# A change to a kernel

A Trainium2 kernel in raw Bass. Each change is traced through the code before it is run; then its result is given, and at the end why.

## The inputs

From the reference program:

~~~python
D_MODEL = 1024
BATCH = 1
SEQ = 256
DEPTH = 2
CHUNK = 64
Q_BLOCK = 128
N_A_LAYERS = DEPTH // 2
N_B_LAYERS = DEPTH - N_A_LAYERS
CONV_WIDTH = 31
N_HEADS = 8
QK_NOPE_DIM = 128
QK_ROPE_DIM = 64
QK_DIM = QK_NOPE_DIM + QK_ROPE_DIM
V_HEAD_DIM = 128
KV_LORA_RANK = D_MODEL // 4
Q_LORA_RANK = 3 * KV_LORA_RANK // 2
ROPE_THETA = 10000.0
SOFTMAX_SCALE = QK_DIM ** -0.5
N_GROUPS = 4
EXPERTS_PER_GROUP = 8
N_EXPERTS = N_GROUPS * EXPERTS_PER_GROUP
TOP_K_IN_GROUP = 2
D_EXPERT = D_MODEL // 2
EPS = 1e-6
MASK_VALUE = -1e30
kernel_name = "conv_mla_yoco_hier_moe_block"
_drawn_inputs = setup_inputs
def setup_inputs(seed: int = 0) -> dict:
    key = jax.random.key(seed)
    ks = iter(jax.random.split(key, 40))
    def nrm(shape, scale):
        return jax.random.normal(next(ks), shape, jnp.float32) * scale
    def gain(shape):
        return 1.0 + nrm(shape, 0.05)
    D, NA, NB, L = D_MODEL, N_A_LAYERS, N_B_LAYERS, DEPTH
    x = nrm((BATCH, SEQ, D), 1.0)
    offsets = jax.random.randint(next(ks), (BATCH, 1), 0, 64) * CHUNK
    positions = (jnp.arange(SEQ, dtype=jnp.int32)[None, :] + offsets).astype(jnp.int32)
    return {
        "x": x,
        "positions": positions,
        "a_norm_g": gain((NA, D)),
        "a_pw1_w": nrm((NA, D, 2 * D), D ** -0.5),
        "a_pw1_b": nrm((NA, 2 * D), 0.01),
        "a_dw_w": nrm((NA, CONV_WIDTH, D), CONV_WIDTH ** -0.5),
        "a_dw_b": nrm((NA, D), 0.01),
        "a_ln_g": gain((NA, D)),
        "a_ln_b": nrm((NA, D), 0.01),
        "a_pw2_w": nrm((NA, D, D), D ** -0.5),
        "a_pw2_b": nrm((NA, D), 0.01),
        "kv_norm_g": gain((D,)),
        "w_dkv": nrm((D, KV_LORA_RANK), D ** -0.5),
        "kv_latent_g": gain((KV_LORA_RANK,)),
        "w_kr": nrm((D, QK_ROPE_DIM), D ** -0.5),
        "w_ukv": nrm((KV_LORA_RANK, N_HEADS * (QK_NOPE_DIM + V_HEAD_DIM)), KV_LORA_RANK ** -0.5),
        "k_norm_g": gain((QK_DIM,)),
        "b_norm_g": gain((NB, D)),
        "w_dq": nrm((NB, D, Q_LORA_RANK), D ** -0.5),
        "q_latent_g": gain((NB, Q_LORA_RANK)),
        "w_uq": nrm((NB, Q_LORA_RANK, N_HEADS * QK_DIM), Q_LORA_RANK ** -0.5),
        "q_norm_g": gain((NB, QK_DIM)),
        "w_o": nrm((NB, N_HEADS * V_HEAD_DIM, D), (N_HEADS * V_HEAD_DIM) ** -0.5),
        "ffn_norm_g": gain((L, D)),
        "w_group": nrm((L, D, N_GROUPS), D ** -0.5),
        "b_group": nrm((L, N_GROUPS), 0.01),
        "w_router": nrm((L, D, N_EXPERTS), D ** -0.5),
        "b_router": nrm((L, N_EXPERTS), 0.01),
        "w_gate_up": nrm((L, N_EXPERTS, D, 2 * D_EXPERT), D ** -0.5),
        "w_down": nrm((L, N_EXPERTS, D_EXPERT, D), D_EXPERT ** -0.5),
    }
def setup_inputs(seed=0):
    import zlib
    import numpy as np
    out = dict(_drawn_inputs(seed))
    spreads = {}
    factors = {'a_pw1_b': 4.057,
     'a_ln_b': 4.956,
     'a_pw2_b': 2.751,
     'kv_latent_g': 2.836,
     'k_norm_g': 4.324,
     'b_norm_g': 3.982,
     'q_latent_g': 3.818,
     'q_norm_g': 3.104,
     'b_group': 3.074,
     'b_router': 3.521}
    for name, (base, spread) in spreads.items():
        noise = np.random.default_rng([zlib.crc32(name.encode()), seed]).standard_normal(out[name].shape)
        drawn = base * np.exp(spread * noise) if base else spread * noise
        out[name] = jnp.asarray(drawn.astype(out[name].dtype))
    for name, factor in factors.items():
        out[name] = (out[name] * factor).astype(out[name].dtype)
    return out
~~~

## The kernel

This version passes the check below. Parts that the changes do not touch are left out, as marked.

~~~python
from contextlib import ExitStack
import numpy as np
import concourse.bass as bass
from concourse import mybir
ALU = mybir.AluOpType
ACT = mybir.ActivationFunctionType
F32 = mybir.dt.float32
F32R = mybir.dt.float32r
I32 = mybir.dt.int32
AX_X = mybir.AxisListType.X
P = 128
EPS = 1e-6
NEG = 1e30
CAP = 64
# ... lines 15 to 17 left out
GROUPS = 4
SPLIT = 5
def trunk_kernel(nc: bass.Bass, a, out):
    _, S, D = a["x"].shape
    L, NE, _, FF2 = a["w_gate_up"].shape
    F = FF2 // 2
    TT = S // P
    KD = D // P
    KF = F // P
# ... lines 27 to 30 left out
    ROPE = a["w_kr"].shape[1]
    HR = ROPE // 2
    QK = a["k_norm_g"].shape[0]
    NOPE = QK - ROPE
# ... lines 35 to 37 left out
    NR = GROUPS + NE
    PASSES = -(-S // CAP)
    PAIRS = NE // 2
    HALF = 512
    assert TT == 2 and D == 2 * HALF and NOPE == P and DV == P and PAIR == P and KF * P == F and NE == 32
    with ExitStack() as ctx:
        def sb(name, shape, dt=F32):
            return ctx.enter_context(nc.sbuf_tensor(name, shape, dt))
        def sem(name):
            return ctx.enter_context(nc.semaphore(name))
        bank = [ctx.enter_context(nc.psum_tensor(f"bank{i}", [P, HALF], F32)) for i in range(8)]
# ... lines 49 to 64 left out
        xn = sb("xn", [P, TT, D])
        xT = sb("xT", [P, KD, S])
        NC_ = PASSES * NE + 2
        ident = sb("ident", [P, P])
        upto = sb("upto", [P, P])
        ones = sb("ones", [P, P])
# ... lines 71 to 78 left out
        wr = sb("wr", [P, L, KD, NR])
        br = sb("br", [P, L, NR])
        qk_gr = sb("qk_gr", [P, 2, ROPE])
        mask = sb("mask", [P, S])
        inv_freq = sb("inv_freq", [P, HR])
        pos_i = sb("pos_i", [P, TT], I32)
# ... lines 85 to 93 left out
        gex = sb("gex", [P, TT, GROUPS])
        gsm = sb("gsm", [P, TT])
        gw = sb("gw", [P, TT])
# ... lines 97 to 100 left out
        oh1 = sb("oh1", [P, TT, NE])
        oh2 = sb("oh2", [P, TT, NE])
# ... lines 103 to 105 left out
        w1 = sb("w1", [P, TT])
        w2 = sb("w2", [P, TT])
        picked = sb("picked", [P, TT, NE])
        slot = sb("slot", [P, TT, NC_])
        gate = sb("gate", [P, TT, NC_])
        cmx = sb("cmx", [P, 4])
        npairs_i = sb("npairs_i", [P, 1], I32)
        gate_c = sb("gate_c", [P, 1])
# ... lines 114 to 124 left out
        with ExitStack() as sparse:
            def moe_sb(name, shape, dt=F32):
                return sparse.enter_context(nc.sbuf_tensor(name, shape, dt))
            x_hi, x_lo = moe_sb("x_hi", [P, TT, D], F32R), moe_sb("x_lo", [P, TT, D], F32R)
# ... lines 129 to 132 left out
            pickT = moe_sb("pickT", [P, S], F32R)
# ... lines 134 to 138 left out
        sil = xT_flat[:, n_hid:n_hid + KF * CAP].rearrange("p (k c) -> p k c", k=KF)
# ... lines 140 to 161 left out
        pw2_b_row = view(7168, D)
# ... lines 163 to 165 left out
        krh = view(5120, TT, H, ROPE)
        qrr = view(6144, TT, H, ROPE)
# ... lines 168 to 179 left out
        cn = xn[:, 0, :]
        ckv_n = xn[:, 0, 0:TT * RKV].rearrange("p (t c) -> p t c", t=TT)
        cq_n = xn[:, 1, 0:TT * RQ].rearrange("p (t c) -> p t c", t=TT)
        kr_raw = xn[:, 0, 512:512 + TT * ROPE].rearrange("p (t c) -> p t c", t=TT)
        kr_rot = xn[:, 0, 640:640 + TT * ROPE].rearrange("p (t c) -> p t c", t=TT)
        sq_tmp = xT2[:, 0:6, :].rearrange("p a b -> p (a b)")
        rot_tmp = [view(13312 + i * 512, TT, H, HR) for i in range(4)]
# ... lines 187 to 190 left out
        for name, ap, n in (
# ... lines 192 to 195 left out
            ("k_gn", a["k_norm_g"][0:NOPE], 1), ("q_gn", a["q_norm_g"][0][0:NOPE], 1),
# ... lines 197 to 203 left out
        def over(ap, n):
            return ap.unsqueeze(2).to_broadcast([P, ap.shape[1], n])
# ... lines 206 to 209 left out
        def head_block(n):
# ... lines 211 to 213 left out
            return (dst[0:ROPE if rot else P, 4 * hg:4 * hg + 4, t * P:(t + 1) * P], rot,
# ... lines 215 to 223 left out
        x_in, w_pw1 = sem("x_in"), [sem(f"w_pw1_{i}") for i in range(KD)]
        w_pw2 = sem("w_pw2")
        rows_in, small_in, small2_in = sem("rows_in"), sem("small_in"), sem("small2_in")
        zeroed, const_ready = sem("zeroed"), sem("const_ready")
        cols_tr, cols_ready = sem("cols_tr"), sem("cols_ready")
        dve_step = sem("dve_step")
        rn_ready = sem("rn_ready")
        ssq, rms_ready, xn_ready, tr_done, xT_ready = sem("ssq"), sem("rms_ready"), sem("xn_ready"), sem("tr_done"), sem("xT_ready")
        h_ready = [sem(f"h_ready{i}") for i in range(5)]
        xT2_ready = sem("xT2_ready")
        pw1_done, sg_ready, u_ready, u_zero = sem("pw1_done"), sem("sg_ready"), sem("u_ready"), sem("u_zero")
        tap_done, diag_ready, pe_conv_done = sem("tap_done"), sem("diag_ready"), sem("pe_conv_done")
        conv_done, mean_done, diff_ready = sem("conv_done"), sem("mean_done"), sem("diff_ready")
        sq_ready, var_done, lstd_ready, dn_ready = sem("sq_ready"), sem("var_done"), sem("lstd_ready"), sem("dn_ready")
        c_ready, pw2_done, hb_ready = sem("c_ready"), sem("pw2_done"), sem("hb_ready")
# ... lines 239 to 244 stand in the diff
                "unit_in0", "unit_in1", "unit_in2", "unit_in3", "unit_in4", "unit_in5",
                "chunk_free", "hi_ready", "lo_ready", "pick_ready", "pw_ready", "g_done", "xg_ready", "xtr_done", "xhi_ready",
                "xs_ready", "u_ready", "sum_done", "silu_done", "hid_ready", "down_done", "pair_done", "y_ready",
                "back_done", "pickT_ready", "y_hi_ready", "s_done", "s_added")})
        w_c, w_uq, w_ukv, w_o = sem("w_c"), sem("w_uq"), sem("w_ukv"), sem("w_o")
        ang_ready, trig = sem("ang_ready"), sem("trig")
        c_done, csq, crms_ready, cn_ready = sem("c_done"), sem("csq"), sem("crms_ready"), sem("cn_ready")
        ctr_done, cT_ready = sem("ctr_done"), sem("cT_ready")
        kvmm_done, kv_evac, qmm_done, q_evac = sem("kvmm_done"), sem("kv_evac"), sem("qmm_done"), sem("q_evac")
        kr_ready = sem("kr_ready")
        kss_ready, krms_ready, k_ready = sem("kss_ready"), sem("krms_ready"), sem("k_ready")
        qss_ready, qrms_ready, q_ready = sem("qss_ready"), sem("qrms_ready"), sem("q_ready")
        hd_tr, hd_dve, hd_act = sem("hd_tr"), sem("hd_dve"), sem("hd_act")
        sc_done, smax_ready, exp_done, p_ready = sem("sc_done"), sem("smax_ready"), sem("exp_done"), sem("p_ready")
        ptr_done, pT_dve, pT_act = sem("ptr_done"), sem("pT_dve"), sem("pT_act")
        o_done, o_dve, o_act, wo_done = sem("o_done"), sem("o_dve"), sem("o_act"), sem("wo_done")
        out_done = sem("out_done")
        block = ctx.enter_context(nc.Block())
        @block.sync
        def _(sp):
# ... lines 265 to 267 left out
            for i in range(KD):
                c0 = (i % 2) * D + (i // 2) * 2 * P
# ... lines 270 to 276 left out
            def experts(l, first):
# ... lines 278 to 281 left out
                sp.wait_ge(npairs_ready, l + 1)
                n_pairs = sp.value_load(npairs_i[0:1, 0:1], min_val=PAIRS, max_val=PAIRS * PASSES)
                with sp.Fori(1, n_pairs) as it:
                    ex = (it % PAIRS) * 2
                    for u in range(6):
                        if u == 2:
                            sp.wait_ge(e["down_done"], it)
                        elif u == 5:
                            sp.wait_ge(e["pair_done"], it + 1)
# ... lines 291 to 293 left out
                return n_pairs
# ... lines 295 to 299 left out
            sp.dma_start(gain, a["ffn_norm_g"][0:1].to_broadcast([P, D])).then_inc(gain_in, 16)
# ... lines 301 to 303 left out
            sp.dma_start(w_dkvr_sb[:, :, RKV:RKV + ROPE], a["w_kr"].rearrange("(k p) c -> p k c", p=P)).then_inc(w_c, 16)
# ... lines 305 to 308 left out
            sp.wait_ge(E[0]["pair_done"], n0 + 1)
            sp.dma_start(w_o_sb, a["w_o"][0].rearrange("(k p) c -> p k c", p=P)).then_inc(w_o, 16)
            def first_after_attention(u):
                if u == 0:
                    sp.wait_ge(qmm_done, 6)
                    sp.wait_ge(kvmm_done, 8)
                    sp.dma_start(gain, a["ffn_norm_g"][1:2].to_broadcast([P, D])).then_inc(gain_in, 16)
# ... lines 316 to 325 left out
        def _(pool):
            nc.gpsimd.memset(ident[:, :], 0.0).then_inc(zeroed, 1)
            nc.gpsimd.memset(upto[:, :], 1.0).then_inc(zeroed, 1)
            nc.gpsimd.memset(mask[:, :], 0.0).then_inc(zeroed, 1)
# ... lines 330 to 333 left out
            nc.gpsimd.affine_select(out=upto[:, :], in_=upto[:, :], compare_op=ALU.is_ge, fill=0.0, base=0,
                                    pattern=[[1, P]], channel_multiplier=-1).then_inc(const_ready, 1)
            nc.gpsimd.memset(mask[0:CHUNK, S - CHUNK:S], -NEG).then_inc(const_ready, 1)
            nc.gpsimd.memset(ones[:, :], 1.0).then_inc(const_ready, 1)
            nc.gpsimd.memset(mean_w[:, :], 1.0 / D).then_inc(const_ready, 1)
            nc.gpsimd.memset(eps_c[:, :], EPS).then_inc(const_ready, 1)
            nc.gpsimd.memset(slot[:, :, :], -1.0).then_inc(const_ready, 1)
            nc.gpsimd.memset(gate[:, :, :], 0.0).then_inc(const_ready, 1)
            nc.gpsimd.iota(iota_i[:, :], pattern=[[1, CAP]], base=0, channel_multiplier=0).then_inc(const_ready, 1)
            for half in range(2):
                nc.gpsimd.affine_select(out=both[:, :], in_=both[:, :], compare_op=ALU.not_equal, fill=1.0, base=-half * CAP,
                                        pattern=[[-1, CAP]], channel_multiplier=1).then_inc(const_ready, 1)
                pool.wait_ge(const_ready, 10 + half)
            nc.gpsimd.memset(u_sb[:, :, 0:PAD], 0.0).then_inc(u_zero, 1)
            pool.wait_ge(small_in, 16)
            pool.wait_ge(xn_ready, 2)
            for t in range(TT):
                nc.gpsimd.tensor_tensor(h[:, t, :], h[:, t, :], pw2_b_row, ALU.add).then_inc(hb_ready, 1)
        @block.scalar
        def _(act):
# ... lines 354 to 369 stand in the diff
                        act.wait_ge(x_in, 16)
                        act.wait_ge(const_ready, 11)
                    else:
                        act.wait_ge(h_ready[i], 2 * t + 2)
                    nc.scalar.activation(xn[:, t, :], h[:, t, :], ACT.Square,
                                         accum_out=ss[:, t:t + 1]).then_inc(ssq, 1)
# ... lines 376 to 381 stand in the diff
            act.wait_ge(cols_ready, 1)
            diags = iter(range(N_PE * CW))
            for m in range(KD):
                act.wait_ge(pw1_done, m + 1)
                if m >= 2:
# ... lines 387 to 397 left out
            act.wait_ge(var_done, 1)
            nc.scalar.activation(std_t, bank[1][:, 0:S], ACT.Sqrt, bias=eps_c[:, :]).then_inc(lstd_ready, 1)
            for m in range(KD):
                act.wait_ge(dn_ready, m + 1)
                nc.scalar.activation(cv[:, m, :], cv[:, m, :], ACT.Silu, scale=col("ln_g", m), bias=col("ln_b", m)).then_inc(c_ready, 1)
# ... lines 403 to 417 stand in the diff
                            act.wait_ge(e[f"unit_in{c // 4 + c // 8}"], 16 * it + 16)
                        if c % 8 >= SPLIT:
                            act.wait_ge(e["chunk_free"], 16 * it + 8 + c - SPLIT + 1)
                        elif c % 8 < 8 - SPLIT:
                            act.wait_ge(e["chunk_free"], 16 * it + c + SPLIT + 1)
                        nc.scalar.copy(w_hi[:, c % 8 % SPLIT, :], raw[:, raw_at(c), :]).then_inc(e["hi_ready"], 1)
                def out_of(banks, dst, wait, n, done):
                    act.wait_ge(e[wait], n)
                    nc.scalar.copy(dst[:, 0:HALF], bank[banks][:, :])
                    nc.scalar.copy(dst[:, HALF:D], bank[banks + 1][:, :]).then_inc(e[done], 1)
                def gated_high(n):
                    act.wait_ge(e["pair_done"], n)
                    act.wait_ge(e["pickT_ready"], n)
                    for b in range(2):
                        ins = nc.scalar.activation(y_hi[:, b * HALF:(b + 1) * HALF], bank[2 + b][:, :], ACT.Copy, scale=gate_c[:, :])
                    ins.then_inc(e["y_hi_ready"], 1)
                def silu(n):
                    act.wait_ge(e["sum_done"], n)
                    nc.scalar.activation(sil[:, :, :], bank[0][:, 0:KF * CAP].rearrange("p (k c) -> p k c", k=KF),
                                         ACT.Silu).then_inc(e["silu_done"], 1)
                def tokens_high(n):
                    act.wait_ge(e["xtr_done"], n)
                    for b in range(2):
# ... lines 441 to 451 stand in the diff
                    high(it, 8, 10)
                    silu(2 * it + 1)
                    act.wait_ge(e["back_done"], it + 1)
                    nc.scalar.copy(gate_c[:, :], bank[1][:, S:S + 1])
                    nc.scalar.copy(pickT[:, :], bank[1][:, 0:S]).then_inc(e["pickT_ready"], 1)
                    high(it, 10, 16)
                    out_of(0, u_rows, "chunk_free", 16 * it + 24, "u_ready")
# ... lines 459 to 464 stand in the diff
            for b in range(4):
                act.wait_ge(xT_ready, 8 + b + 1)
                t, kh = b // 2, b % 2
                for j in range(4):
                    k = 4 * kh + j
# ... lines 470 to 479 left out
            for t in range(TT):
# ... lines 481 to 483 left out
                nc.scalar.activation(sc_junk(4 + t, ROPE), bank[4 + t][:, RKV:RKV + ROPE], ACT.Square, scale=rn[:, t:t + 1],
# ... lines 485 to 487 left out
            for t in range(TT):
                act.wait_ge(q_evac, 3 * t + 3)
                for hh in range(H):
                    i = t * H + hh
                    nc.scalar.activation(arena[:, 9216 + i * QK:9216 + (i + 1) * QK], q_h[:, t, hh, :], ACT.Square,
                                         accum_out=ss_h[:, 1, i:i + 1]).then_inc(qss_ready, 1)
            act.wait_ge(qss_ready, TT * H)
            nc.scalar.activation(r_h[:, 1, :], ss_h[:, 1, :], ACT.Sqrt, scale=1.0 / QK, bias=eps_c[:, :]).then_inc(qrms_ready, 1)
            act.wait_ge(kr_ready, 1)
            for t in range(TT):
                for ch in range(4):
                    act.wait_ge(kvmm_done, 4 * t + ch + 1)
                    src = bank[4 + ch][:, :].rearrange("p (h w d) -> p h w d", h=2, w=2)
                    for w in range(2):
                        i = t * H + 2 * ch + w
                        nc.scalar.activation(arena[:, 9216 + i * NOPE:9216 + (i + 1) * NOPE], src[:, w, 0, :], ACT.Square,
                                             accum_out=ss_h[:, 0, i:i + 1]).then_inc(kss_ready, 1)
                    nc.scalar.copy(k_tok[:, t, 2 * ch:2 * ch + 2, :], src[:, :, 0, :])
                    nc.scalar.copy(v_tok[:, t, 2 * ch:2 * ch + 2, :], src[:, :, 1, :]).then_inc(kv_evac, 1)
                act.wait_ge(kss_ready, (t + 1) * H)
                nc.scalar.activation(r_h[:, 0, t * H:(t + 1) * H], ss_h[:, 0, t * H:(t + 1) * H], ACT.Sqrt, scale=1.0 / QK,
                                     bias=ss_kr[:, t:t + 1]).then_inc(krms_ready, 1)
            for n in range(1, 16, 2):
                act.wait_ge(hd_tr, n + 1)
                dst, rot, g = head_block(n)
                if rot:
                    nc.scalar.copy(dst, bank[n % 8][0:ROPE, :].rearrange("p (h q) -> p h q", h=4)).then_inc(hd_act, 1)
# ... lines 515 to 517 left out
            for t in range(TT):
                act.wait_ge(smax_ready, t + 1)
                for hh in range(H):
                    sc = (sc0 if t == 0 else sc1)[:, hh, :]
                    nc.scalar.activation(sc, sc, ACT.Exp, bias=smax[:, t, hh:hh + 1],
                                         accum_out=ssum[:, t, hh:hh + 1]).then_inc(exp_done, 1)
                for n in ((1,), (3, 5))[t]:
                    act.wait_ge(ptr_done, n + 1)
                    nc.scalar.copy(prob_block(n), bank[prob_bank(n)][:, :].rearrange("p (a q) -> p a q", a=4)).then_inc(pT_act, 1)
                act.wait_ge(o_done, 2 * t + 2)
                nc.scalar.copy(oT[:, 4:8, t * P:(t + 1) * P], bank[1][:, :].rearrange("p (h q) -> p h q", h=4)).then_inc(o_act, 1)
            experts(1)
        @block.tensor
        def _(pe):
# ... lines 532 to 538 left out
            def norm(i):
                for b in range(4):
                    t, kh = b // 2, b % 2
                    if i == 0:
                        pe.wait_ge(xn_ready, t + 1)
                    else:
                        pe.wait_ge(h_ready[i], b + 1)
                    for j in range(4):
                        k = 4 * kh + j
                        ins = nc.tensor.transpose(bank[b][:, j * P:(j + 1) * P], (xn if i == 0 else h)[:, t, k * P:(k + 1) * P], ident[:, :])
# ... lines 549 to 590 left out
            def experts(l):
                e = E[l]
                norm(1 + 2 * l)
                if l == 0:
                    pe.wait_ge(small2_in, 16 * (4 * L + 4))
                pe.wait_ge(xT_ready, 4 * (2 + 2 * l))
                for t in range(TT):
                    for k in range(KD):
                        ins = nc.tensor.matmul(bank[4][:, t * CAP:t * CAP + NR], xT[:, k, t * P:(t + 1) * P], wr[:, l, k, :],
                                               start=(k == 0), stop=(k == KD - 1))
                ins.then_inc(logits_done, 1)
# ... lines 602 to 610 stand in the diff
                        for i, (t, part) in enumerate(((0, x_hi), (0, x_lo), (1, x_hi), (1, x_lo))):
                            ins = nc.tensor.matmul(bank[4 + b][:, :], pick[:, t, :], part[:, t, b * HALF:(b + 1) * HALF],
                                                   start=(i == 0), stop=(i == 3))
                    ins.then_inc(e["g_done"], 1)
                def tokens_across(n):
                    pe.wait_ge(e["xg_ready"], n)
# ... lines 617 to 620 left out
                def gate_up(it, stationary, first, last):
                    for c in range(first, last):
                        pe.wait_ge(e["lo_ready"], 16 * it + c + 1)
                        for part in (w_hi, w_lo):
                            for b in range(2):
                                ins = nc.tensor.matmul(bank[b][:, :], stationary[:, c - first, :],
                                                       part[:, c % 8 % SPLIT, b * HALF:(b + 1) * HALF],
                                                       start=(c == first and part is w_hi), stop=(c == last - 1 and part is w_lo))
                        ins.then_inc(e["chunk_free"], 1)
# ... lines 630 to 635 left out
                def add_parts(n):
                    pe.wait_ge(e["u_ready"], n)
                    for m in range(2 * KF):
                        ins = nc.tensor.matmul(bank[0][:, m * CAP:(m + 1) * CAP], u_rows[:, m * P:(m + 1) * P], both[:, :],
                                               start=True, stop=True)
                    ins.then_inc(e["sum_done"], 1)
                def scatter(j, it, added, base):
# ... lines 643 to 647 left out
                    for y in (y_hi, y_lo):
                        ins = nc.tensor.matmul(bank[6 + j % 2][:, :], pickT[:, t * P:(t + 1) * P],
                                               y[:, hf * HALF:(hf + 1) * HALF], start=(y is y_hi), stop=(y is y_lo))
                    ins.then_inc(e["s_done"], 1)
                def way_back(n):
# ... lines 653 to 655 left out
                    for t in range(TT):
                        ins = nc.tensor.matmul(bank[1][:, S:S + 1], pw[:, t, :], ones[:, 0:1], start=(t == 0), stop=(t == TT - 1))
# ... lines 658 to 661 left out
                pe.wait_ge(npairs_ready, l + 1)
                n_pairs = pe.value_load(npairs_i[0:1, 0:1], min_val=PAIRS, max_val=PAIRS * PASSES)
                with pe.Fori(0, n_pairs) as it:
# ... lines 665 to 675 left out
                    pe.wait_ge(e["pickT_ready"], it + 2)
# ... lines 677 to 682 left out
                    down(1, e["pair_done"])
# ... lines 684 to 788 left out
        def _(dve):
            dve_n = [0]
            V = nc.vector
            def link(ins):
                dve_n[0] += 1
                ins.then_inc(dve_step, 1)
                dve.wait_ge(dve_step, dve_n[0])
# ... lines 796 to 802 left out
            def across(i, g):
                for b in range(4):
                    t, kh = b // 2, b % 2
                    dve.wait_ge(tr_done, 4 * i + b + 1)
                    V.tensor_tensor(xT[:, 4 * kh:4 * kh + 4, t * P:(t + 1) * P], bank[b][:, :].rearrange("p (k q) -> p k q", k=4),
                                    over(col(g, 4 * kh, 4), P), ALU.mult).then_inc(xT_ready, 1)
            def inverse_rms(i):
                dve.wait_ge(rms_ready, i + 1)
                V.reciprocal(rn[:, :], rms[:, 0:2]).then_inc(rn_ready, 1)
            inverse_rms(0)
            dve.wait_ge(rn_ready, 1)
            for t in range(TT):
                V.tensor_scalar(xn[:, t, :], h[:, t, :], rn[:, t:t + 1], None, ALU.mult).then_inc(xn_ready, 1)
# ... lines 816 to 818 left out
            p1 = float(np.float32(np.floor(TWO_PI * 2 ** 8) / 2 ** 8))
            p2 = float(np.floor((TWO_PI - p1) * 2 ** 20) / 2 ** 20)
            p3 = float(np.float32(TWO_PI - p1 - p2))
            dve.wait_ge(small2_in, 16 * (4 * L + 4))
            link(V.tensor_copy(pos_f[:, :], pos_i[:, :]))
            for t in range(TT):
                ins = V.tensor_scalar(ang[:, t, :], inv_freq[:, :], pos_f[:, t:t + 1], None, ALU.mult)
            link(ins)
            link(V.tensor_scalar(ang_k[:, :, :], ang[:, :, :], 1.0 / TWO_PI, None, ALU.mult))
            link(V.tensor_scalar(ang_k[:, :, :], ang_k[:, :, :], MAGIC, None, ALU.add))
            link(V.tensor_scalar(ang_k[:, :, :], ang_k[:, :, :], -MAGIC, None, ALU.add))
            for part in (p1, p2):
                link(V.scalar_tensor_tensor(out=ang[:, :, :], in0=ang_k[:, :, :], scalar=-part, in1=ang[:, :, :],
                                            op0=ALU.mult, op1=ALU.add))
            link(V.scalar_tensor_tensor(out=ang[:, :, :], in0=ang_k[:, :, :], scalar=-p3, in1=ang[:, :, :],
                                        op0=ALU.mult, op1=ALU.add))
            PI_IN = float(np.nextafter(np.float32(np.pi), np.float32(0)))
            V.tensor_scalar(ang[:, :, :], ang[:, :, :], PI_IN, -PI_IN, ALU.min, ALU.max).then_inc(ang_ready, 1)
            dve.wait_ge(u_zero, 1)
            def glu(m):
                dve.wait_ge(sg_ready, m + 1)
                V.scalar_tensor_tensor(out=u_sb[:, m, PAD:PAD + S], in0=bank[4 + m % 4][:, 0:S], scalar=col("pw1_b", m),
                                       in1=sg[:, m % 2, :], op0=ALU.add, op1=ALU.mult).then_inc(u_ready, 1)
            taps, last_tap = 0, {}
            for m0 in range(0, KD - N_PE, 2):
# ... lines 844 to 847 left out
                for w in range(CW):
# ... lines 849 to 851 left out
                    for m in (m0, m0 + 1):
                        if w == 0:
                            ins = V.tensor_scalar(cv[:, m, :], u_sb[:, m, 0:S], dwT[:, m, 0:1], col("dw_b", m), ALU.mult, ALU.add)
                        else:
                            dve.wait_ge(tap_done, last_tap[m])
                            ins = V.scalar_tensor_tensor(out=cv[:, m, :], in0=u_sb[:, m, w:w + S], scalar=dwT[:, m, w:w + 1],
                                                         in1=cv[:, m, :], op0=ALU.mult, op1=ALU.add)
# ... lines 859 to 864 left out
            for i in range(N_PE):
                m = KD - N_PE + i
                dve.wait_ge(pe_conv_done, i + 1)
                V.tensor_scalar(cv[:, m, :], bank[2 + i][:, 0:S], col("dw_b", m), None, ALU.add).then_inc(conv_done, 1)
# ... lines 869 to 873 left out
            link(V.reciprocal(rstd_t, std_t))
# ... lines 875 to 877 left out
            for j in range(4):
                t, hf = j // 2, j % 2
                dve.wait_ge(pw2_done, j + 1)
                V.tensor_tensor(h[:, t, hf * HALF:(hf + 1) * HALF], bank[4 + j][:, :], h[:, t, hf * HALF:(hf + 1) * HALF],
                                ALU.add).then_inc(h_ready[1], 1)
            def experts(l):
                e = E[l]
                across(1 + 2 * l, f"ffn_norm_g{l}")
                inverse_rms(1 + 2 * l)
                dve.wait_ge(rn_ready, 2 + 2 * l)
                dve.wait_ge(gain_in, 16 * (l + 1))
                for t in range(TT):
                    V.scalar_tensor_tensor(out=xn[:, t, :], in0=h[:, t, :], scalar=rn[:, t:t + 1], in1=gain,
                                           op0=ALU.mult, op1=ALU.mult).then_inc(xn_ready, 1)
# ... lines 892 to 897 stand in the diff
                    ins = V.scalar_tensor_tensor(out=lg[:, t, :], in0=bank[4][:, t * CAP:t * CAP + NR], scalar=rn[:, t:t + 1],
                                                 in1=br[:, l, :], op0=ALU.mult, op1=ALU.add)
                link(ins)
                link(V.tensor_reduce(gmx[:, :], lg[:, :, 0:G], AX_X, ALU.max))
                V.tensor_tensor(gex[:, :, :], lg[:, :, 0:G], over(gmx[:, :], G), ALU.subtract).then_inc(gexp_in, 1)
                link(V.tensor_tensor(geq[:, :, :], lg[:, :, 0:G], over(gmx[:, :], G), ALU.is_equal))
                link(V.tensor_tensor(geq[:, :, :], geq[:, :, :], iota_m[:, 0:G].unsqueeze(1).to_broadcast([P, TT, G]), ALU.mult))
                link(V.tensor_reduce(gix[:, :], geq[:, :, :], AX_X, ALU.min))
                link(V.tensor_tensor(geq[:, :, :], iota_m[:, 0:G].unsqueeze(1).to_broadcast([P, TT, G]), over(gix[:, :], G), ALU.is_equal))
                link(V.tensor_scalar(geq[:, :, :], geq[:, :, :], NEG, -NEG, ALU.mult, ALU.add))
                link(V.tensor_tensor(em[:, :, :].rearrange("p t (g x) -> p t g x", g=G),
                                     lg[:, :, G:NR].rearrange("p t (g x) -> p t g x", g=G),
                                     geq[:, :, :].unsqueeze(3).to_broadcast([P, TT, G, EG]), ALU.add))
                im = iota_m[:, 0:NE].unsqueeze(1).to_broadcast([P, TT, NE])
                for mx, oh in ((mx1, oh1), (mx2, oh2)):
                    link(V.tensor_reduce(mx[:, :], em[:, :, :], AX_X, ALU.max))
                    link(V.tensor_tensor(eeq[:, :, :], em[:, :, :], over(mx[:, :], NE), ALU.is_equal))
                    link(V.tensor_tensor(eeq[:, :, :], eeq[:, :, :], im, ALU.mult))
                    link(V.tensor_reduce(eix[:, :], eeq[:, :, :], AX_X, ALU.min))
                    link(V.tensor_tensor(oh[:, :, :], im, over(eix[:, :], NE), ALU.is_equal))
                    if mx is mx1:
                        link(V.scalar_tensor_tensor(out=em[:, :, :], in0=oh[:, :, :], scalar=-2 * NEG, in1=em[:, :, :],
# ... lines 920 to 948 stand in the diff
                        V.tensor_tensor(w_lo[:, c % 8 % SPLIT, :], raw[:, raw_at(c), :], w_hi[:, c % 8 % SPLIT, :],
                                        ALU.subtract).then_inc(e["lo_ready"], 1)
                def one_hot(n):
                    for s in range(2):
                        for t in range(TT):
                            ins = V.tensor_scalar(pick[:, t, s * CAP:(s + 1) * CAP], iota[:, :],
                                                  slot[:, t, bass.ds(2 * n + s, 1)], None, ALU.is_equal)
                    ins.then_inc(e["pick_ready"], 1)
                def gated(n):
                    for s in range(2):
                        for t in range(TT):
                            ins = V.tensor_scalar(pw[:, t, s * CAP:(s + 1) * CAP], iota[:, :],
                                                  slot[:, t, bass.ds(2 * n + s, 1)], gate[:, t, bass.ds(2 * n + s, 1)],
                                                  ALU.is_equal, ALU.mult)
                    ins.then_inc(e["pw_ready"], 1)
                def tokens_low(n):
                    dve.wait_ge(e["xhi_ready"], n)
                    for b in range(2):
                        ins = V.tensor_tensor(xs[:, :, 4 * b:4 * b + 4, CAP:PAIR].rearrange("p s k c -> p k s c"),
                                              bank[4 + b][:, :].rearrange("p (k s c) -> p k s c", k=4, s=2),
                                              xs[:, :, 4 * b:4 * b + 4, 0:CAP].rearrange("p s k c -> p k s c"), ALU.subtract)
                    ins.then_inc(e["xs_ready"], 1)
                def hidden(n, s):
                    dve.wait_ge(e["silu_done"], n)
                    V.tensor_tensor(hid[:, s, :, s * CAP:(s + 1) * CAP], sil[:, :, :],
                                    bank[0][:, KF * CAP:2 * KF * CAP].rearrange("p (k c) -> p k c", k=KF),
                                    ALU.mult).then_inc(e["hid_ready"], 1)
                def gated_low(n):
                    dve.wait_ge(e["y_hi_ready"], n)
                    for b in range(2):
                        ins = V.scalar_tensor_tensor(out=y_lo[:, b * HALF:(b + 1) * HALF], in0=bank[2 + b][:, :], scalar=gate_c[:, :],
                                                     in1=y_hi[:, b * HALF:(b + 1) * HALF], op0=ALU.mult, op1=ALU.subtract)
                    ins.then_inc(e["y_ready"], 1)
                def add_scattered(j, it, added):
                    t, hf = j // 2, j % 2
# ... lines 984 to 1004 stand in the diff
                    add_scattered(0, it, e["s_added"])
                    add_scattered(1, it, e["s_added"])
                    low(it, 8, 9)
                    hidden(2 * it + 1, 0)
                    add_scattered(2, it, e["s_added"])
                    add_scattered(3, it, e["s_added"])
                    low(it, 9, 13)
                    dve.wait_ge(e["back_done"], it + 1)
                    one_hot(it + 1)
# ... lines 1014 to 1019 stand in the diff
            experts(0)
            across(2, "b_norm_g")
            inverse_rms(2)
            dve.wait_ge(trig, 2)
            link(V.tensor_tensor(cos[:, :, :], cos[:, :, :], cos[:, :, :], ALU.mult))
            link(V.tensor_scalar(cos[:, :, :], cos[:, :, :], -2.0, 1.0, ALU.mult, ALU.add))
            dve.wait_ge(crms_ready, 1)
            link(V.reciprocal(rr[:, 2:4], rms[:, 2:4]))
# ... lines 1028 to 1030 left out
            def latents(dst, b, g, w, n):
                dve.wait_ge(ctr_done, n)
                V.tensor_tensor(dst, bank[b][:, 0:w * S].rearrange("p (k q) -> p k q", k=w), over(g, S), ALU.mult).then_inc(cT_ready, 1)
# ... lines 1034 to 1036 left out
            link(V.reciprocal(rr[:, 0:2], rms[:, 0:2]))
            for t in range(TT):
                V.tensor_scalar(kr_raw[:, t, :], bank[4 + t][:, RKV:RKV + ROPE], rn[:, t:t + 1], None, ALU.mult)
                V.tensor_scalar(ckv_n[:, t, :], bank[4 + t][:, 0:RKV], rn[:, t:t + 1], rr[:, t:t + 1], ALU.mult,
                                ALU.mult).then_inc(cn_ready, 1)
            V.tensor_scalar(ss_kr[:, :], ss_kr[:, :], 1.0 / QK, EPS, ALU.mult, ALU.add).then_inc(kr_ready, 1)
            def rotate(dst, src, shape, tmp):
                def like(x):
                    return x if len(shape) == 3 else x.unsqueeze(2).to_broadcast([P, TT, H, HR])
                lo, hi = (slice(0, HR), slice(HR, ROPE))
# ... lines 1047 to 1054 left out
                link(V.tensor_tensor(pick_(dst, hi), tmp[2], tmp[3], ALU.add))
# ... lines 1056 to 1062 left out
            link(V.tensor_tensor(kr_raw, kr_raw, qk_gr[:, 0, :].unsqueeze(1).to_broadcast([P, TT, ROPE]), ALU.mult))
            rotate(kr_rot, kr_raw, (P, TT, HR), [t[:, :, 0, :] for t in rot_tmp])
# ... lines 1065 to 1069 left out
            link(V.reciprocal(r_h[:, 1, :], r_h[:, 1, :]))
            q_all = q_tok.rearrange("p t (h c) -> p (t h) c", h=H)
            link(V.tensor_tensor(q_all, q_all, over(r_h[:, 1, :], QK), ALU.mult))
            q_r = q_h[:, :, :, NOPE:QK]
            link(V.tensor_tensor(q_r, q_r, qk_gr[:, 1, :].unsqueeze(1).unsqueeze(1).to_broadcast([P, TT, H, ROPE]), ALU.mult))
            rotate(qrr, q_r, (P, TT, H, HR), rot_tmq)
            V.memset(cmx[:, 0:1], 0.0).then_inc(q_ready, 1)
            for t in range(TT):
# ... lines 1078 to 1080 left out
                link(V.reciprocal(rk, rk))
                V.tensor_tensor(k_tok[:, t, :, :], k_tok[:, t, :, :], over(rk, NOPE), ALU.mult)
                ins = V.tensor_tensor(krh[:, t, :, :], kr_rot[:, t, :].unsqueeze(1).to_broadcast([P, H, ROPE]), over(rk, ROPE), ALU.mult)
            ins.then_inc(k_ready, 1)
            for n in range(0, 16, 2):
                dve.wait_ge(hd_tr, n + 1)
                dst, rot, g = head_block(n)
                if rot:
                    V.tensor_copy(dst, bank[n % 8][0:ROPE, :].rearrange("p (h q) -> p h q", h=4)).then_inc(hd_dve, 1)
                else:
                    V.tensor_scalar(dst, bank[n % 8][:, :].rearrange("p (h q) -> p h q", h=4), g, None, ALU.mult).then_inc(hd_dve, 1)
            scale = float(QK) ** -0.5
# ... lines 1093 to 1103 left out
            def probs(t):
# ... lines 1105 to 1107 left out
                V.tensor_tensor(sc, sc, over(sinv[:, t, :], (t + 1) * P), ALU.mult).then_inc(p_ready, 1)
# ... lines 1109 to 1114 left out
            def add_attention(t):
                for hf in range(2):
                    dve.wait_ge(wo_done, 2 * t + hf + 1)
                    V.tensor_tensor(h[:, t, hf * HALF:(hf + 1) * HALF], bank[wo_bank(2 * t + hf)][:, :],
                                    h[:, t, hf * HALF:(hf + 1) * HALF], ALU.add).then_inc(h_ready[3], 1)
# ... lines 1120 to 1159 left out
~~~

## The check

Each version is built for the chip and then run in the instruction-level simulator with its race detector on. The run must end, and the outputs must be finite and agree with the reference within bounds. A version can fail by a data race, a semaphore race, a deadlock, NaN or inf, wrong values, a read of memory that it has not written, or a refusal by the build. The simulator fills memory that was never written with NaN and refuses most reads of bytes that still belong to an earlier tile. The race detector takes semaphore waits and drains, with what follows from them, as order. Queue order serves between TensorE's matmuls and transposes, except in the row-tile case below; on another engine it does not order a compute instruction's write after an earlier compute instruction's read, whatever the distance. It also counts as data races, when nothing orders them, two engines on one PSUM bank and 32-partition quadrant, reads included; two matmuls from different row tiles of one tiling mode into one bank and quadrant; and two Pool instructions in which different Q7 cores both read or both write the same 16 partitions, the cores being counted from each operand's start partition. A wait on an engine's compute instruction covers its earlier compute instructions. Most reads of SBUF or PSUM bytes last written under another tensor's name are refused, padding included.

## Change 1, to the kernel above

~~~diff
--- before.py
+++ after.py
@@ -239,6 +239,7 @@
         gain_in, xh_ready, xsplit_ready, logits_done = sem("gain_in"), sem("xh_ready"), sem("xsplit_ready"), sem("logits_done")
         gexp_in, gexp_ready, eexp_in, eexp_ready = sem("gexp_in"), sem("gexp_ready"), sem("eexp_in"), sem("eexp_ready")
         mask_ready, pos_done, npairs_ready = sem("mask_ready"), sem("pos_done"), sem("npairs_ready")
+        count_done = sem("count_done")
         E = []
         for l in range(L):
             E.append({n: sem(f"{n}_{l}") for n in (
@@ -354,16 +355,6 @@
             for r, n, ap in row_loads:
                 act.dma_start(rows[r:r + n, :], ap).then_inc(rows_in, 16)
             act.dma_start(dw_rows[0:CW, :], a["a_dw_w"][0]).then_inc(rows_in, 16)
-            act.dma_start(pw2_b_row, a["a_pw2_b"].to_broadcast([P, D])).then_inc(small_in, 16)
-            for l in range(L):
-                act.dma_start(wr[:, l, :, 0:GROUPS], a["w_group"][l].rearrange("(k p) g -> p k g", p=P)).then_inc(small2_in, 16)
-                act.dma_start(wr[:, l, :, GROUPS:NR], a["w_router"][l].rearrange("(k p) g -> p k g", p=P)).then_inc(small2_in, 16)
-                act.dma_start(br[:, l, 0:GROUPS], a["b_group"][l:l + 1].to_broadcast([P, GROUPS])).then_inc(small2_in, 16)
-                act.dma_start(br[:, l, GROUPS:NR], a["b_router"][l:l + 1].to_broadcast([P, NE])).then_inc(small2_in, 16)
-            act.dma_start(qk_gr[:, 0, :], a["k_norm_g"][NOPE:QK].unsqueeze(0).to_broadcast([P, ROPE])).then_inc(small2_in, 16)
-            act.dma_start(qk_gr[:, 1, :], a["q_norm_g"][0:1, NOPE:QK].to_broadcast([P, ROPE])).then_inc(small2_in, 16)
-            act.dma_start(inv_freq[:, :], a["inv_freq"].to_broadcast([P, HR])).then_inc(small2_in, 16)
-            act.dma_start(pos_i[:, :], a["positions"][0].rearrange("(t p) -> p t", p=P), allow_slow_non_contiguous=True).then_inc(small2_in, 16)
             def norm(i):
                 for t in range(TT):
                     if i == 0:
@@ -376,6 +367,16 @@
                 act.wait_ge(ssq, 2 * i + 2)
                 nc.scalar.activation(rms[:, 0:2], ss[:, 0:2], ACT.Sqrt, scale=1.0 / D, bias=eps_c[:, :]).then_inc(rms_ready, 1)
             norm(0)
+            act.dma_start(pw2_b_row, a["a_pw2_b"].to_broadcast([P, D])).then_inc(small_in, 16)
+            for l in range(L):
+                act.dma_start(wr[:, l, :, 0:GROUPS], a["w_group"][l].rearrange("(k p) g -> p k g", p=P)).then_inc(small2_in, 16)
+                act.dma_start(wr[:, l, :, GROUPS:NR], a["w_router"][l].rearrange("(k p) g -> p k g", p=P)).then_inc(small2_in, 16)
+                act.dma_start(br[:, l, 0:GROUPS], a["b_group"][l:l + 1].to_broadcast([P, GROUPS])).then_inc(small2_in, 16)
+                act.dma_start(br[:, l, GROUPS:NR], a["b_router"][l:l + 1].to_broadcast([P, NE])).then_inc(small2_in, 16)
+            act.dma_start(qk_gr[:, 0, :], a["k_norm_g"][NOPE:QK].unsqueeze(0).to_broadcast([P, ROPE])).then_inc(small2_in, 16)
+            act.dma_start(qk_gr[:, 1, :], a["q_norm_g"][0:1, NOPE:QK].to_broadcast([P, ROPE])).then_inc(small2_in, 16)
+            act.dma_start(inv_freq[:, :], a["inv_freq"].to_broadcast([P, HR])).then_inc(small2_in, 16)
+            act.dma_start(pos_i[:, :], a["positions"][0].rearrange("(t p) -> p t", p=P), allow_slow_non_contiguous=True).then_inc(small2_in, 16)
             act.wait_ge(ang_ready, 1)
             nc.scalar.activation(sin[:, :, :], ang[:, :, :], ACT.Sin).then_inc(trig, 1)
             nc.scalar.activation(cos[:, :, :], ang[:, :, :], ACT.Sin, scale=0.5).then_inc(trig, 1)
@@ -403,15 +404,6 @@
             def experts(l):
                 e = E[l]
                 norm(1 + 2 * l)
-                for t in range(TT):
-                    act.wait_ge(xn_ready, 2 * (1 + l) + t + 1)
-                    nc.scalar.copy(x_hi[:, t, :], xn[:, t, :]).then_inc(xh_ready, 1)
-                act.wait_ge(gexp_in, l + 1)
-                nc.scalar.activation(gex[:, :, :], gex[:, :, :], ACT.Exp).then_inc(gexp_ready, 1)
-                act.wait_ge(eexp_in, l + 1)
-                nc.scalar.activation(w2[:, :], w2[:, :], ACT.Exp).then_inc(eexp_ready, 1)
-                act.wait_ge(npairs_ready, l + 1)
-                n_pairs = act.value_load(npairs_i[0:1, 0:1], min_val=PAIRS, max_val=PAIRS * PASSES)
                 def high(it, first, last):
                     for c in range(first, last):
                         if c % 4 == 0:
@@ -441,11 +433,21 @@
                         ins = nc.scalar.copy(xs[:, :, 4 * b:4 * b + 4, 0:CAP].rearrange("p s k c -> p k s c"),
                                              bank[4 + b][:, :].rearrange("p (k s c) -> p k s c", k=4, s=2))
                     ins.then_inc(e["xhi_ready"], 1)
+                for t in range(TT):
+                    act.wait_ge(xn_ready, 2 * (1 + l) + t + 1)
+                    nc.scalar.copy(x_hi[:, t, :], xn[:, t, :]).then_inc(xh_ready, 1)
+                act.wait_ge(gexp_in, l + 1)
+                nc.scalar.activation(gex[:, :, :], gex[:, :, :], ACT.Exp).then_inc(gexp_ready, 1)
+                high(0, 0, SPLIT - 1)
+                act.wait_ge(eexp_in, l + 1)
+                nc.scalar.activation(w2[:, :], w2[:, :], ACT.Exp).then_inc(eexp_ready, 1)
+                high(0, SPLIT - 1, SPLIT)
                 out_of(4, xg, "g_done", 1, "xg_ready")
                 tokens_high(1)
                 nc.scalar.activation(warm[:, :], eps_c[:, :], ACT.Silu)
-                with act.Fori(0, n_pairs) as it:
-                    high(it, 0, SPLIT)
+                act.wait_ge(npairs_ready, l + 1)
+                n_pairs = act.value_load(npairs_i[0:1, 0:1], min_val=PAIRS, max_val=PAIRS * PASSES)
+                def pair(it):
                     gated_high(it + 1)
                     high(it, SPLIT, 8)
                     out_of(0, u_rows, "chunk_free", 16 * it + 16, "u_ready")
@@ -459,6 +461,10 @@
                     out_of(4, xg, "g_done", it + 2, "xg_ready")
                     silu(2 * it + 2)
                     tokens_high(it + 2)
+                pair(0)
+                with act.Fori(1, n_pairs) as it:
+                    high(it, 0, SPLIT)
+                    pair(it)
                 gated_high(n_pairs + 1)
             experts(0)
             norm(2)
@@ -602,9 +608,9 @@
                 pe.wait_ge(mask_ready, l + 1)
                 nc.tensor.matmul(bank[5][:, 0:NE], upto[:, :], picked[:, 0, :], start=True, stop=True)
                 nc.tensor.matmul(bank[5][:, NE:2 * NE], ones[:, :], picked[:, 0, :], start=True, stop=False)
-                nc.tensor.matmul(bank[5][:, NE:2 * NE], upto[:, :], picked[:, 1, :], start=False, stop=True)
-                nc.tensor.matmul(bank[5][:, 2 * NE:3 * NE], ones[:, :], picked[:, 0, :], start=True, stop=False)
-                nc.tensor.matmul(bank[5][:, 2 * NE:3 * NE], ones[:, :], picked[:, 1, :], start=False, stop=True).then_inc(pos_done, 1)
+                nc.tensor.matmul(bank[5][:, NE:2 * NE], upto[:, :], picked[:, 1, :], start=False, stop=True).then_inc(pos_done, 1)
+                nc.tensor.matmul(bank[6][:, 0:NE], ones[:, :], picked[:, 0, :], start=True, stop=False)
+                nc.tensor.matmul(bank[6][:, 0:NE], ones[:, :], picked[:, 1, :], start=False, stop=True).then_inc(count_done, 1)
                 def gather(n):
                     pe.wait_ge(e["pick_ready"], n)
                     for b in range(2):
@@ -892,6 +898,11 @@
                 for t in range(TT):
                     dve.wait_ge(xh_ready, 2 * l + t + 1)
                     V.tensor_tensor(x_lo[:, t, :], xn[:, t, :], x_hi[:, t, :], ALU.subtract).then_inc(xsplit_ready, 1)
+                V.memset(gate_c[:, :], 0.0)
+                V.tensor_scalar(pickT[:, :], mask[:, :], 0.0, None, ALU.mult).then_inc(e["pickT_ready"], 1)
+                V.memset(bank[2][:, :], 0.0)
+                V.memset(bank[3][:, :], 0.0).then_inc(e["pair_done"], 1)
+                V.memset(cmx[:, 0:1], 0.0).then_inc(e["chunk_free"], 8)
                 G = GROUPS
                 dve.wait_ge(logits_done, l + 1)
                 for t in range(TT):
@@ -920,29 +931,11 @@
                                                     op0=ALU.mult, op1=ALU.add))
                 V.tensor_tensor(picked[:, :, :], oh1[:, :, :], oh2[:, :, :], ALU.add).then_inc(mask_ready, 1)
                 V.tensor_tensor(w2[:, :], mx2[:, :], mx1[:, :], ALU.subtract).then_inc(eexp_in, 1)
-                dve.wait_ge(gexp_ready, l + 1)
-                link(V.tensor_reduce(gsm[:, :], gex[:, :, :], AX_X, ALU.add))
-                link(V.reciprocal(gw[:, :], gsm[:, :]))
-                dve.wait_ge(eexp_ready, l + 1)
-                link(V.tensor_scalar(w1[:, :], w2[:, :], 1.0, None, ALU.add))
-                link(V.reciprocal(w1[:, :], w1[:, :]))
-                link(V.tensor_tensor(w1[:, :], w1[:, :], gw[:, :], ALU.mult))
-                link(V.tensor_tensor(w2[:, :], w1[:, :], w2[:, :], ALU.mult))
-                link(V.tensor_tensor(oh1[:, :, :], oh1[:, :, :], over(w1[:, :], NE), ALU.mult))
-                link(V.tensor_tensor(oh2[:, :, :], oh2[:, :, :], over(w2[:, :], NE), ALU.mult))
-                link(V.tensor_tensor(oh1[:, :, :], oh1[:, :, :], oh2[:, :, :], ALU.add))
-                for q in range(PASSES):
-                    V.tensor_copy(gate[:, :, q * NE:(q + 1) * NE], oh1[:, :, :])
                 dve.wait_ge(pos_done, l + 1)
                 link(V.tensor_tensor(eeq[:, :, :], bank[5][:, 0:TT * NE].rearrange("p (t x) -> p t x", t=TT), picked[:, :, :], ALU.mult))
                 for q in range(PASSES):
                     ins = V.tensor_scalar(slot[:, :, q * NE:(q + 1) * NE], eeq[:, :, :], -1.0 - q * CAP, None, ALU.add)
                 link(ins)
-                link(V.tensor_reduce(cmx[:, 0:1], bank[5][:, 2 * NE:3 * NE], AX_X, ALU.max))
-                for q in range(1, PASSES):
-                    link(V.tensor_scalar(cmx[:, q:q + 1], cmx[:, 0:1], q * CAP + 0.5, float(PAIRS), ALU.is_ge, ALU.mult))
-                link(V.tensor_reduce(cmx[:, 0:1], cmx[:, 1:PASSES], AX_X, ALU.add))
-                V.tensor_scalar(npairs_i[:, :], cmx[:, 0:1], float(PAIRS), None, ALU.add).then_inc(npairs_ready, 1)
                 def low(it, first, last):
                     for c in range(first, last):
                         dve.wait_ge(e["hi_ready"], 16 * it + c + 1)
@@ -984,21 +977,34 @@
                     dve.wait_ge(e["s_done"], 4 * it + 1 + j)
                     V.tensor_tensor(h[:, t, hf * HALF:(hf + 1) * HALF], bank[6 + j % 2][:, :],
                                     h[:, t, hf * HALF:(hf + 1) * HALF], ALU.add).then_inc(added, 1)
+                one_hot(0)
+                dve.wait_ge(count_done, l + 1)
+                link(V.tensor_reduce(cmx[:, 0:1], bank[6][:, 0:NE], AX_X, ALU.max))
+                for q in range(1, PASSES):
+                    link(V.tensor_scalar(cmx[:, q:q + 1], cmx[:, 0:1], q * CAP + 0.5, float(PAIRS), ALU.is_ge, ALU.mult))
+                link(V.tensor_reduce(cmx[:, 0:1], cmx[:, 1:PASSES], AX_X, ALU.add))
+                V.tensor_scalar(npairs_i[:, :], cmx[:, 0:1], float(PAIRS), None, ALU.add).then_inc(npairs_ready, 1)
+                low(0, 0, SPLIT)
+                tokens_low(1)
+                dve.wait_ge(gexp_ready, l + 1)
+                link(V.tensor_reduce(gsm[:, :], gex[:, :, :], AX_X, ALU.add))
+                link(V.reciprocal(gw[:, :], gsm[:, :]))
+                dve.wait_ge(eexp_ready, l + 1)
+                link(V.tensor_scalar(w1[:, :], w2[:, :], 1.0, None, ALU.add))
+                link(V.reciprocal(w1[:, :], w1[:, :]))
+                link(V.tensor_tensor(w1[:, :], w1[:, :], gw[:, :], ALU.mult))
+                link(V.tensor_tensor(w2[:, :], w1[:, :], w2[:, :], ALU.mult))
+                link(V.tensor_tensor(oh1[:, :, :], oh1[:, :, :], over(w1[:, :], NE), ALU.mult))
+                link(V.tensor_tensor(oh2[:, :, :], oh2[:, :, :], over(w2[:, :], NE), ALU.mult))
+                link(V.tensor_tensor(oh1[:, :, :], oh1[:, :, :], oh2[:, :, :], ALU.add))
+                for q in range(PASSES):
+                    V.tensor_copy(gate[:, :, q * NE:(q + 1) * NE], oh1[:, :, :])
                 dve.wait_ge(dve_step, dve_n[0])
-                one_hot(0)
-                dve.wait_ge(logits_done, l + 1)
-                V.memset(gate_c[:, :], 0.0)
-                V.tensor_scalar(pickT[:, :], mask[:, :], 0.0, None, ALU.mult).then_inc(e["pickT_ready"], 1)
-                V.memset(bank[2][:, :], 0.0)
-                V.memset(bank[3][:, :], 0.0).then_inc(e["pair_done"], 1)
                 for s in range(2):
                     V.memset(hid[:, s, :, (1 - s) * CAP:(2 - s) * CAP], 0.0)
-                V.memset(sil[:, 0, 0:1], 0.0).then_inc(e["chunk_free"], 8)
                 dve.wait_ge(npairs_ready, l + 1)
                 n_pairs = dve.value_load(npairs_i[0:1, 0:1], min_val=PAIRS, max_val=PAIRS * PASSES)
-                tokens_low(1)
-                with dve.Fori(0, n_pairs) as it:
-                    low(it, 0, SPLIT)
+                def pair(it):
                     gated_low(it + 1)
                     low(it, SPLIT, 8)
                     gated(it)
@@ -1014,6 +1020,10 @@
                     low(it, 13, 16)
                     hidden(2 * it + 2, 1)
                     tokens_low(it + 2)
+                pair(0)
+                with dve.Fori(1, n_pairs) as it:
+                    low(it, 0, SPLIT)
+                    pair(it)
                 gated_low(n_pairs + 1)
                 for j in range(4):
                     add_scattered(j, n_pairs, h_ready[2 + 2 * l])
~~~

### Trace

1. Hunks in order.
- A new semaphore, `count_done`.
- ACT's issue of the `small_in` and `small2_in` DMAs moves behind `norm(0)`.
- ACT `experts`: `x_hi` copies and both Exps move below the helpers. `high(0, ...)` is peeled and `value_load` comes later. `pair(0)` runs first, then `Fori(1, n_pairs)`.
- PE: the totals move from bank 5 to bank 6 and signal `count_done`. `pos_done` comes earlier.
- DVE: `gate_c`, `pickT` and the bank 2 and 3 memsets move before the logits. The 8 for `chunk_free` rides on a `cmx` memset.
- DVE: the gate arithmetic (`gsm`, `gw`, `w1`, `w2`, `oh1`, `oh2`, `gate`) moves behind `tokens_low(1)`.
- DVE: the count, `npairs_i` and `low(0, 0, SPLIT)` move ahead of it. The memset of `sil` goes, and the loop is peeled.

2. Could the late DMAs starve something? `norm(0)` on ACT waits for `x_in`, `const_ready` 11 and its own `ssq`. Pool reaches 11 before `pool.wait_ge(small_in, 16)`, so `norm(0)` needs none of the moved loads. DVE waits for `small2_in` at 16*(4L+4), and the number of loads is unchanged. No cycle.

3. Early DVE memsets of banks 2 and 3. `across` reads them on DVE, and queue order does not order a later write. `inverse_rms(1 + 2 * l)` increments `rn_ready` after those reads, and `dve.wait_ge(rn_ready, 2 + 2 * l)` waits for 2 (l=0) and 4 (l=1). Calls 0, 1, 2, 3 give exactly 1 to 4. A wait on an engine's compute instruction covers its earlier compute instructions, so these writes are ordered. PE finished its transposes before `tr_done`.

4. `gate_c` and `pickT` at l=1. DVE has followed `wo_done` and `tr_done`, so PE's attention and layer 0 reads are finished. ACT's read of `gate_c` precedes `y_hi_ready`, which DVE awaited. `mask` comes from Pool through `const_ready`, then ACT, then `rms_ready`. ACT's `gated_high(1)` waits for `pair_done` and `pickT_ready`, each 1 from DVE. Closed. The operands are those of the removed lines.

5. `chunk_free`. `high(0, 0, 5)` waits for c+6 at c=0, 1, 2, which is 6, 7, 8, all met by the memset's 8; c=3 and 4 wait for nothing here. PE adds to it only after `lo_ready`, which DVE raises later, so the two sources do not mix. c=5 waits for 9, c=6 for 10, c=7 for 11, which need PE's chunks 0, 1, 2.

6. Bank 6. Its earlier readers (pw2 or attention sums on DVE) precede `h_ready[1 + 2l]`, awaited by PE's `norm`. The first later writer, scatter j=0, needs `y_hi` and `y_lo`, made after DVE's linked reduce of bank 6. Meanwhile DVE reads bank 5 under `pos_done` while PE writes bank 6, a different bank. `pick_ready` follows the linked read of bank 5, so `gather(1)` is safe too. Each accumulation group opens with `start=True`, and the cleared bits of columns 0:NE in bank 5 need no further sum.

7. Deadlock in the new prologue? DVE: `eexp_in`, slots, `one_hot(0)`, `npairs_ready`, then `low` waits for `hi_ready` 1 to 5. ACT: `gexp_in` met, `high(0,0,4)`, `eexp_in` met, Exp, fifth chunk, then `g_done` from PE after `pick_ready`. Then `xg_ready`, `xtr_done`, `xhi_ready`, and `tokens_low(1)` passes. Units 0 and 1 come from SP lines left out; `npairs_ready` is raised before `low` anyway. No cycle in the printed lines.

8. Aliases: `hid` and `sil` lie in `xT_flat`, which PE reads for the logits. The `hid` memsets now follow `dve.wait_ge(logits_done, l + 1)` by far, and `sil` is written by ACT before DVE reads it. `w_hi` is written after `gexp_in`, itself after `logits_done`. The removed `sil` memset supplied only the increment, now elsewhere.

9. The gate chain. `link(... oh1 + oh2)` is followed by
`V.tensor_copy(gate[:, :, q * NE:(q + 1) * NE], oh1[:, :, :])` for q=0..3, with no increment. Next is `dve.wait_ge(dve_step, dve_n[0])`. Does this cover the copies? No: the last counted instruction is the linked addition before them. Formerly the copies stood before `link(... eeq ...)` and several more links, and those waits covered them.

10. Who reads `gate`? `gated(0)` in `pair(0)`, `gate[:, t, bass.ds(2 * n + s, 1)]`, columns 0 and 1, written by the q=0 copy. Waits on DVE between:
- `npairs_ready` l+1: incremented before the copies.
- `y_hi_ready` 1: ACT needs `pair_done` 1 and `pickT_ready` 1, both older than the copies.
- `hi_ready` 6, 7, 8: ACT waits for `chunk_free` 9, 10, 11, PE's chunks 0 to 2. These need `lo_ready` 1 to 3 and `xs_ready` 1, again raised before the copies.

11. Could PE carry a newer DVE event? `gated_low(1)` increments `y_ready` after the copies. If PE awaited `y_ready` before chunk 2, `chunk_free` 11 would carry it. The loop's opening lines on PE are left out. `gate_up` itself, as printed, waits only for `lo_ready`, and its `start`/`stop` with `c - first` make it a whole half pair of eight chunks. The scatter calls' place against it is not visible. DVE adds the scattered blocks after `gated(it)`, which fits PE scattering after the first half. No printed line gives the order.

12. Does the engine order this read after write? The Trainium skill's VectorE page states that the drain does not make a same-engine read after write safe, though one intervening op removed the measured stale read. The check counts waits and drains as order, and the kernel itself adds waits for such pairs even at a distance, such as `dve.wait_ge(tap_done, last_tap[m])` and ACT's wait for its own `pickT_ready`. Distance alone is therefore a poor defence under this detector.

13. Remaining places. `cmx` memset against the later reduce: many links between. The `w2` exchange: `eexp_in`, then `eexp_ready`. `oh1` and `oh2` are linked; PE reads `picked`, not these. Peeling keeps every semaphore number, since `pair(0)` uses it=0 and the loop continues at 1.

14. Weighing: the only printed access left without a wait is the read of `gate` in `gated(0)` after the unlinked copies. The forecast is a data race on `gate` at layer 0. The doubts are the hidden order on PE and the detector's treatment of a distant same-queue read after write.

Verdict before the run: it fails with a data race (chance of passing: 30 in 100).

### Result

The version failed with a data race.

~~~text
RaceCondition: Single-core race (core 0)
READ(gate) without proper synchronization with prior op WRITE(gate) which is DVE instruction #307, but this READ is only synchronized with DVE instructions through #306.
Prior Instruction I-2842 : DVE TensorCopy wait:S[dve_step]>=45 out=[dt.float32@gate_set:[[260, 128], [130, 2], [1, 32]]] in=[dt.float32@oh1_set:[[64, 128], [1, 64]]] 
Current Instruction I-2868 : DVE TensorScalarPtr out=[dt.float32@xT_set+1280:[[2048, 128], [1, 64]]] in=[dt.float32@iota_set:[[64, 128], [1, 64]], dt.float32@slot_set:[[260, 128], [1, 1]], dt.float32@gate_set:[[260, 128], [1, 1]]] op0=AluOpType.is_equal reverse0=False op1=AluOpType.mult reverse1=False apply_transpose=False is_tensor_scalar_addr=False is_scalar_tensor_tensor=False is_tensor_tensor_scan=False negate_second_output=False 
~~~

## Trying a fix

Steps 9 and 10 found it. WRITE(gate), #307, I-2842, is the q=0 `V.tensor_copy`; its own wait, `dve_step` 45, counts only the addition into `oh1`. READ(gate), I-2868 in `gated(0)`, is ordered through #306. The last copy needs an awaited increment.

~~~diff
--- before.py
+++ after.py
@@ -999,6 +999,6 @@
                 link(V.tensor_tensor(oh1[:, :, :], oh1[:, :, :], oh2[:, :, :], ALU.add))
                 for q in range(PASSES):
-                    V.tensor_copy(gate[:, :, q * NE:(q + 1) * NE], oh1[:, :, :])
-                dve.wait_ge(dve_step, dve_n[0])
+                    ins = V.tensor_copy(gate[:, :, q * NE:(q + 1) * NE], oh1[:, :, :])
+                link(ins)
                 for s in range(2):
                     V.memset(hid[:, s, :, (1 - s) * CAP:(2 - s) * CAP], 0.0)
~~~

`link(ins)` increments `dve_step` on the last copy and waits for it, which covers the earlier copies before `gated(0)`. The count in `dve_n` follows automatically, and the replaced wait was already met by the preceding link. No cycle arises, since DVE waits only for itself. The later `hid` memsets reach PE through `hid_ready`. The remaining risk is a second race hidden by the first, in the peeled prologue or a left-out line. Chance of passing: 85 in 100.

The patched version passed the check.

The run confirms the cause: with `link(ins)` on the fourth copy the check passes, though the patched version was not run on a chip. The patch cures the fault, since one increment and its wait cover all four copies. It keeps the whole change. That PE sees those memsets through `hid_ready` is likely: its wait is left out.

## Why change 1 failed

The rule comes from the check's text: waits and drains count as order, and a wait on an engine's compute instruction covers its earlier compute instructions, not its later ones. Before change 1 the same unlinked copies stood ahead of `link(V.tensor_tensor(eeq...` and further links, whose waits covered them.

On a chip (not run), the Trainium skill's VectorE page says that the drain does not make a same-engine read after write safe, yet one intervening op removed the measured stale read. Three copies, two `hid` memsets, two ops of `gated_low(1)` and three of `low` stand between, so likely only the checker objects.

The trace in hindsight. The forecast was right, and by the right cause. Steps 9 and 10 decided it, and both hold. Step 11 left PE's wait for `y_ready` open because those lines are left out; the message settles it, since no newer DVE event reached the read. Step 12's doubt about distance is settled too: the checker gave it no credit. The scatter wait in step 6, the SP units in step 7, the place of `hid` in step 8 and the `xs_ready` wait in step 10 also rested on left-out lines; the patched version's pass shows no fault there. Step 14's layer 0 is right: the message names no layer, but each `experts` call makes 35 links up to these copies, so a `dve_step` of 45 there can only belong to layer 0.

To carry over. When a block that ends in unlinked writes is moved behind the links that used to follow it, check which increment the next wait really counts. A wait for `dve_n[0]` covers nothing issued after the last `link`.
